# A change to a kernel

A Trainium2 kernel in Tile. Each change is traced through the code before it is run; then its result is given, and at the end why.

## The inputs

From the reference program:

~~~python
D_MODEL = 1024
BATCH = 1
SEQ = 512
DEPTH = 2
N_A = DEPTH // 2
N_B = DEPTH - N_A
CONV_W = 3
HEAD_DIM = 64
N_HEADS = D_MODEL // HEAD_DIM
N_KV_HEADS = 4
GROUP = N_HEADS // N_KV_HEADS
WINDOW = 128
BLOCK = 128
ROT_DIM = HEAD_DIM // 4
ROPE_THETA = 500000.0
D_FF = ((8 * D_MODEL // 3 + 255) // 256) * 256
EPS = 1e-6
NEG = -1e30
kernel_name = "yoco_shortconv_swa_sink_hybrid"
_drawn_inputs = setup_inputs
def setup_inputs(seed: int = 0) -> dict:
    key = jax.random.key(seed)
    ks = jax.random.split(key, 24)
    f32 = jnp.float32
    D, F = D_MODEL, D_FF
    QD = N_HEADS * HEAD_DIM
    KVD = N_KV_HEADS * HEAD_DIM
    def nrm(k, shape, fan_in):
        return jax.random.normal(k, shape, f32) * (fan_in ** -0.5)
    def gain(k, shape):
        return 1.0 + 0.05 * jax.random.normal(k, shape, f32)
    return {
        "x": jax.random.normal(ks[0], (BATCH, SEQ, D), f32),
        "a_pre_norm": gain(ks[1], (N_A, D)),
        "a_w_in": nrm(ks[2], (N_A, D, 3 * D), D),
        "a_conv_w": nrm(ks[3], (N_A, CONV_W, D), CONV_W),
        "a_w_out": nrm(ks[4], (N_A, D, D), D),
        "a_post_norm": gain(ks[5], (N_A, D)),
        "ffn_pre_norm": gain(ks[6], (DEPTH, D)),
        "ffn_w_gate_up": nrm(ks[7], (DEPTH, D, 2 * F), D),
        "ffn_w_down": nrm(ks[8], (DEPTH, F, D), F),
        "ffn_post_norm": gain(ks[9], (DEPTH, D)),
        "kv_norm": gain(ks[10], (D,)),
        "w_kv": nrm(ks[11], (D, 2 * KVD), D),
        "b_pre_norm": gain(ks[12], (N_B, D)),
        "b_w_q": nrm(ks[13], (N_B, D, QD), D),
        "b_sinks": 0.5 * jax.random.normal(ks[14], (N_B, N_HEADS), f32),
        "b_w_o": nrm(ks[15], (N_B, QD, D), QD),
        "b_post_norm": gain(ks[16], (N_B, D)),
    }
def setup_inputs(seed=0):
    import zlib
    import numpy as np
    out = dict(_drawn_inputs(seed))
    spreads = {}
    factors = {'b_sinks': 5.944}
    for name, (base, spread) in spreads.items():
        noise = np.random.default_rng([zlib.crc32(name.encode()), seed]).standard_normal(out[name].shape)
        drawn = base * np.exp(spread * noise) if base else spread * noise
        out[name] = __import__('jax').numpy.asarray(drawn.astype(out[name].dtype))
    for name, factor in factors.items():
        out[name] = (out[name] * factor).astype(out[name].dtype)
    return out
~~~

## The kernel

This version passes the check below.

~~~python
from contextlib import ExitStack
import numpy as np
import concourse.bass as bass
import concourse.tile as tile
from concourse import mybir
from concourse._compat import with_exitstack
from concourse.masks import make_identity
F32 = mybir.dt.float32
F32R = mybir.dt.float32r
AF = mybir.ActivationFunctionType
ALU = mybir.AluOpType
PSUM = bass.MemoryType.PSUM
P = 128
D = 1024
S = 512
KT = D // P
F = 2816
NF = F // P
ROUNDS = [(0, 6), (6, 14), (14, 22)]
TAIL = 4
LEAD = 2
ORDER = (
    "S0 N1- M0 T0 O- P0 Q0 g0 L0 T1 R- P1 E00 L1 E01 K Q1 Z0 W0 T2 P2 L2 S1 z0 M1 T3 W1 P3 H- L3 W2 G N0 Q2 g1 E10 E11 Q3 Z1 W3 z1"
)
STEP = {
    "S": "scores", "M": "maxima", "E": "exponents", "N": "normalise", "T": "turn", "P": "high",
    "L": "low", "W": "weigh", "O": "out", "Q": "project", "R": "rotate", "H": "split",
    "G": "weights", "g": "weights", "Z": "project", "z": "out",
}
HALVES = [(0, 256), (256, 512)]
HALVES_LAST = HALVES
HD = 64
NH = 16
NKV = 4
NB = 4
EPS = 1e-6
G_APRE, G_APOST, G_KV, G_BPRE, G_BPOST = 0, 8, 16, 24, 32
G_FPRE = (40, 48)
G_FPOST = (56, 64)
G_CONV = 72
N_GAIN = 96
@with_exitstack
def yoco_kernel(
    ctx: ExitStack,
    tc: tile.TileContext,
    xT: bass.AP,
    gains: bass.AP,
    sinks: bass.AP,
    tables: bass.AP,
    w_in: bass.AP,
    w_out: bass.AP,
    w_gu: bass.AP,
    w_dn: bass.AP,
    w_k: bass.AP,
    w_v: bass.AP,
    w_q: bass.AP,
    w_o: bass.AP,
    outT: bass.AP,
):
    nc = tc.nc
    E = mybir.EngineType
    const = ctx.enter_context(tc.tile_pool(name="const", bufs=1))
    big = ctx.enter_context(tc.tile_pool(name="big", bufs=45))
    rows_mix = ctx.enter_context(tc.tile_pool(name="rows_mix", bufs=8))
    wraw = ctx.enter_context(tc.tile_pool(name="wraw", bufs=3))
    wsp = ctx.enter_context(tc.tile_pool(name="wsp", bufs=7))
    sqs = ctx.enter_context(tc.tile_pool(name="sqs", bufs=2))
    small = ctx.enter_context(tc.tile_pool(name="small", bufs=3))
    ps_mm = ctx.enter_context(tc.tile_pool(name="ps_mm", bufs=3, space=PSUM))
    ps_sc = ctx.enter_context(tc.tile_pool(name="ps_sc", bufs=2, space=PSUM))
    ps_pt = ctx.enter_context(tc.tile_pool(name="ps_pt", bufs=2, space=PSUM))
    ps_sm = ctx.enter_context(tc.tile_pool(name="ps_sm", bufs=1, space=PSUM))
    VW = (2 * NKV + 1) * HD
    uid = [0]
    def name(s):
        uid[0] += 1
        return f"{s}_{uid[0]}"
    def slot(s, dt=F32, w=S):
        return big.tile([P, w], dt, tag="slot", name=name(s), padded_shape=[P, S])
    turn = [0]
    def bank(s, pool=None):
        if pool is None:
            pool = (ps_mm, ps_sc, ps_pt, ps_mm, ps_sc, ps_pt, ps_mm)[turn[0] % 7]
            turn[0] += 1
        return pool.tile([P, S], F32, tag="bank", name=name(s))
    def mix_rows(s, dt=F32, w=S):
        return rows_mix.tile([P, w], dt, tag="mix", name=name(s), padded_shape=[P, VW])
    ident = const.tile([P, P], F32, name="ident")
    make_identity(nc, ident)
    ones = const.tile([P, P], F32, name="ones")
    nc.vector.memset(ones, 1.0)
    mhalf = const.tile([P, 4], F32, name="mhalf")
    nc.vector.memset(mhalf, -0.5)
    gt = const.tile([P, N_GAIN], F32, name="gt")
    tb = const.tile([P, 2 * S + 2 * P], F32, name="tb")
    snk = const.tile([P, NH], F32, name="snk")
    nsnk = const.tile([P, NH], F32, name="nsnk")
    def g(col, k):
        return gt[:, col + k : col + k + 1]
    def split_weights(src, n=KT * P, raw=None, cuts=None):
        if raw is None:
            raw = wraw.tile([P, KT * P], F32, tag="raw", name=name("raw"))
            nc.sync.dma_start(raw[:, :n], src)
        hi = wsp.tile([P, KT * P], F32R, tag="whi", name=name("whi"))
        lo = wsp.tile([P, KT * P], F32R, tag="wlo", name=name("wlo"))
        cuts = cuts or [0, n]
        for c0, c1 in zip(cuts, cuts[1:]):
            nc.scalar.activation(hi[:, c0:c1], raw[:, c0:c1], AF.Copy)
            nc.vector.tensor_tensor(
                out=lo[:, c0:c1], in0=raw[:, c0:c1], in1=hi[:, c0:c1].bitcast(F32),
                op=ALU.subtract,
            )
        return hi, lo
    def mm3(out, whi, wlo, xhi, xlo, start, stop, **kw):
        nc.tensor.matmul(out, whi, xlo, start=start, stop=False, **kw)
        nc.tensor.matmul(out, whi, xhi, start=False, stop=False, **kw)
        nc.tensor.matmul(out, wlo, xhi, start=False, stop=stop, **kw)
    def split_gain(h, col, k, hi, lo, c0=0, c1=S):
        nc.scalar.activation(hi[:, c0:c1], h[:, c0:c1], AF.Copy, scale=g(col, k))
        nc.vector.scalar_tensor_tensor(
            out=lo[:, c0:c1], in0=h[:, c0:c1], scalar=g(col, k),
            in1=hi[:, c0:c1].bitcast(F32), op0=ALU.mult, op1=ALU.subtract,
        )
    def add_square(acc, src, k, c0, c1, eng):
        if k == KT - 1 and len(acc) > 1:
            nc.scalar.activation(acc[1][:, c0:c1], src, AF.Square)
            return
        acc = acc[0]
        if k == 0:
            nc.scalar.activation(acc[:, c0:c1], src, AF.Square)
            return
        sq = sqs.tile([P, c1 - c0], F32, tag="sq", name=name("sq"), padded_shape=[P, S])
        nc.scalar.activation(sq, src, AF.Square)
        eng.tensor_tensor(out=acc[:, c0:c1], in0=acc[:, c0:c1], in1=sq, op=ALU.add)
    def token_rstd(accs, c0, c1, rc, pre=None):
        b0, b1 = c0 // P, c1 // P
        pc = ps_sm.tile([P, S], F32, tag="sm", name=name("pc"))
        for b in range(b0, b1):
            for i, a in enumerate(accs):
                nc.tensor.matmul(
                    pc[:, b : b + 1], a[:, b * P : (b + 1) * P], ones[:, 0:1],
                    start=i == 0, stop=i == len(accs) - 1,
                )
        v = small.tile([P, 4], F32, tag="v", name=name("v"))
        if pre is None:
            nc.vector.tensor_scalar(
                out=v[:, b0:b1], in0=pc[:, b0:b1], scalar1=1.0 / D, scalar2=EPS,
                op0=ALU.mult, op1=ALU.add,
            )
        else:
            for b in range(b0, b1):
                nc.vector.tensor_scalar(
                    out=v[:, b : b + 1], in0=pc[:, b : b + 1], scalar1=pre[1][:, b : b + 1],
                    scalar2=EPS, op0=ALU.mult, op1=ALU.add,
                )
        nc.gpsimd.tensor_tensor(
            out=rc[:, b0:b1], in0=v[:, b0:b1], in1=mhalf[:, b0:b1], op=ALU.pow
        )
    def token_rows(rc, c0, c1, pre=None):
        pb = ps_sm.tile([P, S], F32, tag="sm", name=name("pb"))
        for b in range(c0 // P, c1 // P):
            dg = small.tile([P, P], F32, tag="dg", name=name("dg"))
            nc.vector.tensor_scalar(
                out=dg, in0=ident, scalar1=rc[:, b : b + 1],
                scalar2=None if pre is None else pre[0][:, b : b + 1],
                op0=ALU.mult, op1=ALU.bypass if pre is None else ALU.mult,
            )
            nc.tensor.matmul(pb[:, b * P : (b + 1) * P], ones, dg, start=True, stop=True)
        return pb
    hs = [const.tile([P, S], F32, name=f"h{k}") for k in range(KT)]
    first = [wraw.tile([P, KT * P], F32, tag="raw", name=name("raw")) for _ in range(3)]
    nc.sync.dma_start(gt, gains)
    nc.sync.dma_start(hs[0], xT[0])
    nc.sync.dma_start(first[0][:, : 2 * P], w_in[0, 0, :, : 2 * P])
    nc.sync.dma_start(first[1][:, : 2 * P], w_in[0, 1, :, : 2 * P])
    nc.sync.dma_start(hs[1], xT[1])
    nc.sync.dma_start(first[0][:, 2 * P :], w_in[0, 0, :, 2 * P :])
    nc.sync.dma_start(hs[2], xT[2])
    nc.sync.dma_start(first[1][:, 2 * P :], w_in[0, 1, :, 2 * P :])
    for k in range(3, KT):
        nc.sync.dma_start(hs[k], xT[k])
    nc.sync.dma_start(first[2], w_in[0, 2])
    nc.scalar.dma_start(tb, tables)
    nc.scalar.dma_start(snk, sinks.partition_broadcast(P))
    nc.vector.tensor_scalar(out=nsnk, in0=snk, scalar1=-1.0, scalar2=None, op0=ALU.mult)
    ctab, stab = tb[:, 0:S], tb[:, S : 2 * S]
    mask = tb[:, 2 * S : 2 * S + 2 * P]
    class Residual:
        def __init__(self, mix, gpost, gpres, pre=None, halves=HALVES):
            self.mix, self.gpost, self.gpres, self.pre = mix, gpost, gpres, pre
            self.halves = halves
            self.acc = [slot("acc"), slot("acc")]
            self.mix_rc = small.tile([P, 4], F32, tag="mrc", name=name("mrc"))
            self.x = [[None] * KT for _ in gpres]
            if gpres:
                self.acch = slot("acch")
                self.cols = small.tile([P, 4], F32, tag="cols", name=name("cols"))
                self.rows = slot("rrow")
        def split(self, n, k, c0, c1):
            if self.x[n][k] is None:
                self.x[n][k] = (slot("xhi", F32R), slot("xlo", F32R))
            split_gain(hs[k], self.gpres[n], k, *self.x[n][k], c0, c1)
        def sums(self, hf):
            token_rstd(self.acc, *self.halves[hf], self.mix_rc, self.pre)
        def factors(self, hf):
            self.pb = token_rows(self.mix_rc, *self.halves[hf], self.pre)
        def update(self, hf, k0, k1):
            c0, c1 = self.halves[hf]
            for k in range(k0, k1):
                m = self.mix[k]
                nc.vector.tensor_tensor(
                    out=m[:, c0:c1], in0=m[:, c0:c1], in1=self.pb[:, c0:c1], op=ALU.mult
                )
                nc.vector.scalar_tensor_tensor(
                    out=hs[k][:, c0:c1], in0=m[:, c0:c1], scalar=g(self.gpost, k),
                    in1=hs[k][:, c0:c1], op0=ALU.mult, op1=ALU.add,
                )
                if self.gpres:
                    self.split(0, k, c0, c1)
                    add_square([self.acch], hs[k][:, c0:c1], k, c0, c1, nc.gpsimd)
                else:
                    (nc.sync, nc.scalar)[k % 2].dma_start(outT[k, :, c0:c1], hs[k][:, c0:c1])
        def others(self):
            for n in range(1, len(self.gpres)):
                for k in range(KT):
                    self.split(n, k, 0, S)
        def next_sums(self, hf):
            token_rstd([self.acch], *HALVES[hf], self.cols)
        def next_rows(self, hf):
            c0, c1 = HALVES[hf]
            pb = token_rows(self.cols, c0, c1)
            nc.scalar.activation(self.rows[:, c0:c1], pb[:, c0:c1], AF.Copy)
        def step(self, hf, k):
            if (hf, k) == (0, 1):
                self.sums(1)
                self.update(0, 6, 8)
            if (hf, k) == (0, 4):
                self.factors(1)
                self.update(1, 0, 8)
            if (hf, k) == (1, 3):
                self.next_sums(0)
            if (hf, k) == (1, 6):
                self.next_rows(0)
    def project(ps, w, x, halves):
        whi, wlo = w
        for c0, c1 in halves:
            for k in range(KT):
                kk = slice(k * P, (k + 1) * P)
                mm3(ps[:, c0:c1], whi[:, kk], wlo[:, kk], x[k][0][:, c0:c1], x[k][1][:, c0:c1],
                    k == 0, k == KT - 1)
    def project_first(pss, ws, x, then):
        for hf, (c0, c1) in enumerate(HALVES):
            for k in range(KT):
                kk = slice(k * P, (k + 1) * P)
                for ps, (whi, wlo) in zip(pss, ws):
                    mm3(ps[:, c0:c1], whi[:, kk], wlo[:, kk],
                        x[k][0][:, c0:c1], x[k][1][:, c0:c1], k == 0, k == KT - 1)
                then(hf, k)
    FULL = [(0, S)]
    xs = [(slot("xhi", F32R), slot("xlo", F32R)) for _ in range(KT)]
    accx = slot("accx")
    split_gain(hs[0], G_APRE, 0, *xs[0])
    cuts = [0, 2 * P, KT * P]
    ws = [split_weights(None, raw=first[t], cuts=cuts if t < 2 else None) for t in range(3)]
    for k in range(KT):
        if k:
            split_gain(hs[k], G_APRE, k, *xs[k])
    for k in range(KT):
        add_square([accx], hs[k], k, 0, S, nc.gpsimd)
    ys = []
    rows = None
    for f in range(KT):
        if f:
            ws = [split_weights(w_in[f, t]) for t in range(3)]
        pc, pu, pb = bank("pc"), bank("pu"), bank("pb")
        if f == 0:
            for k in range(KT):
                kk = slice(k * P, (k + 1) * P)
                for ps, (whi, wlo) in zip((pc, pu), ws):
                    mm3(ps, whi[:, kk], wlo[:, kk], *xs[k], k == 0, k == KT - 1)
            project(pb, ws[2], xs, FULL)
            rows = slot("rrow")
            cols = small.tile([P, 4], F32, tag="cols", name=name("cols"))
            token_rstd([accx], 0, S, cols)
            pr = token_rows(cols, 0, S)
            nc.scalar.activation(rows, pr, AF.Copy)
        else:
            for ps, w in zip((pc, pu, pb), ws):
                project(ps, w, xs, FULL)
        cr = slot("cr")
        nc.vector.tensor_tensor(out=cr, in0=pc, in1=rows, op=ALU.mult)
        ur = slot("ur")
        nc.vector.tensor_tensor(out=ur, in0=pu, in1=rows, op=ALU.mult)
        cu = slot("cu")
        nc.gpsimd.tensor_tensor(out=cu, in0=cr, in1=ur, op=ALU.mult)
        br = slot("br")
        nc.vector.tensor_tensor(out=br, in0=pb, in1=rows, op=ALU.mult)
        t = slot("t")
        nc.vector.tensor_scalar(
            out=t, in0=cu, scalar1=g(G_CONV, 16 + f), scalar2=None, op0=ALU.mult
        )
        for lag, tap in ((1, 1), (2, 0)):
            nc.vector.scalar_tensor_tensor(
                out=t[:, lag:], in0=cu[:, : S - lag], scalar=g(G_CONV, 8 * tap + f),
                in1=t[:, lag:], op0=ALU.mult, op1=ALU.add,
            )
        y = slot("y")
        nc.gpsimd.tensor_tensor(out=y, in0=t, in1=br, op=ALU.mult)
        hi, lo = slot("yhi", F32R), slot("ylo", F32R)
        nc.scalar.activation(hi, y, AF.Copy)
        nc.vector.tensor_tensor(out=lo, in0=y, in1=hi.bitcast(F32), op=ALU.subtract)
        ys.append((hi, lo))
    def finish(part, load, res, ahead):
        ws = {m: load(m) for m in range(KT - TAIL, KT)}
        ready = []
        with tc.manual_schedule(engines={E.PE}):
            for hf, (c0, c1) in enumerate(res.halves):
                for i, m in enumerate(range(KT - TAIL, KT)):
                    with tc.high_priority():
                        part(m, ws[m], c0, c1, nc.vector)
                    if len(ready) < len(ahead) and (hf == 1 or i > 0):
                        ready.append(ahead[len(ready)]())
                    if hf == 1:
                        if i == 0:
                            res.sums(0)
                        else:
                            if i == 1:
                                res.factors(0)
                            res.update(0, 2 * i - 2, 2 * i)
        return ready
    def mixer_out(wsrc, x, res, ahead, add=False):
        n = len(x)
        mix = res.mix
        def load(m):
            if not add:
                mix[m] = mix_rows("mix")
            return split_weights(wsrc(m), n * P)
        def part(m, w, c0, c1, eng):
            ps = bank("pmix")
            for k in range(n):
                kk = slice(k * P, (k + 1) * P)
                mm3(ps[:, c0:c1], w[0][:, kk], w[1][:, kk], x[k][0][:, c0:c1], x[k][1][:, c0:c1],
                    k == 0, k == n - 1)
            mc = mix[m][:, c0:c1]
            if add:
                nc.vector.tensor_tensor(out=mc, in0=ps[:, c0:c1], in1=mc, op=ALU.add)
                add_square(res.acc, mc, m, c0, c1, eng)
            else:
                nc.vector.tensor_copy(mc, ps[:, c0:c1])
                add_square(res.acc, ps[:, c0:c1], m, c0, c1, eng)
        for m in range(KT - TAIL):
            part(m, load(m), 0, S, nc.gpsimd)
        return finish(part, load, res, ahead)
    def first_weights(l):
        return [lambda f=f, j=j: split_weights(w_gu[l, f, j]) for f in range(2) for j in range(2)]
    res = Residual([None] * KT, G_APOST, [G_FPRE[0]])
    ws = mixer_out(lambda m: w_out[m], ys, res, first_weights(0))
    def ffn(l, before, ws, gpres, ahead):
        xs, rows = before.x[0], before.rows
        mix = [None] * KT
        c2 = small.tile([P, 4], F32, tag="c2", name=name("c2"))
        res = Residual(mix, G_FPOST[l], gpres, (before.cols, c2),
                       HALVES if gpres else HALVES_LAST)
        def gate(pg, pu):
            gr = slot("gr")
            nc.vector.tensor_tensor(out=gr, in0=pg, in1=rows, op=ALU.mult)
            sg = slot("sg")
            nc.scalar.activation(sg, gr, AF.Sigmoid)
            nc.gpsimd.tensor_tensor(out=gr, in0=gr, in1=sg, op=ALU.mult)
            a = slot("a")
            nc.vector.tensor_tensor(out=a, in0=pu, in1=gr, op=ALU.mult)
            hi, lo = slot("ahi", F32R), slot("alo", F32R)
            nc.scalar.activation(hi, a, AF.Copy)
            nc.vector.tensor_tensor(out=lo, in0=a, in1=hi.bitcast(F32), op=ALU.subtract)
            acts.append((hi, lo))
        def weights(f):
            return [split_weights(w_gu[l, f, j]) for j in range(2)]
        for rd, (f0, f1) in enumerate(ROUNDS):
            acts = []
            if rd == 0:
                pss = [bank("pgu") for _ in ws]
                with tc.manual_schedule(engines={E.PE}):
                    project_first(pss, ws, xs, before.step)
                    ws = weights(2)
                    more = [bank("pgu") for _ in ws]
                    for i, (ps, w) in enumerate(zip(more, ws)):
                        project(ps, w, xs, [(0, 256)])
                        if i == 0:
                            before.next_sums(1)
                        project(ps, w, xs, [(256, 512)])
                        if i == 0:
                            before.next_rows(1)
                pss += more
                nc.vector.scalar_tensor_tensor(
                    out=c2, in0=before.cols, scalar=1.0 / D, in1=before.cols,
                    op0=ALU.mult, op1=ALU.mult,
                )
                for i in range(0, len(pss), 2):
                    gate(*pss[i : i + 2])
                f0 = 3
            for f in range(f0, f1):
                pss = []
                for w in weights(f):
                    pss.append(bank("pgu"))
                    project(pss[-1], w, xs, FULL)
                gate(*pss)
            f0 = ROUNDS[rd][0]
            final = rd == len(ROUNDS) - 1
            n = f1 - f0
            def load(m):
                return split_weights(w_dn[l, m, :, f0 * P : f1 * P], n * P)
            def part(m, w, c0, c1, eng):
                ps = bank("pdn")
                for k in range(n):
                    kk = slice(k * P, (k + 1) * P)
                    mm3(ps[:, c0:c1], w[0][:, kk], w[1][:, kk],
                        acts[k][0][:, c0:c1], acts[k][1][:, c0:c1], k == 0, k == n - 1)
                if rd == 0:
                    mix[m] = mix_rows("mix")
                    nc.scalar.activation(mix[m], ps, AF.Copy)
                    return
                mc = mix[m][:, c0:c1]
                nc.vector.tensor_tensor(out=mc, in0=ps[:, c0:c1], in1=mc, op=ALU.add)
                if final:
                    add_square(res.acc, mc, m, c0, c1, eng)
            for m in range(KT - (TAIL if final else 0)):
                part(m, load(m), 0, S, nc.gpsimd)
        return res, finish(part, load, res, ahead)
    def kv_weights(src):
        return lambda: split_weights(src)
    res, ws = ffn(0, res, ws, [G_KV, G_BPRE], [
        kv_weights(w_k[0]), kv_weights(w_k[1]),
        kv_weights(w_v[:, 0 : KT * P]), kv_weights(w_v[:, KT * P :])])
    xkv, xq = res.x
    wk, wv = ws[:2], ws[2:]
    pk = [bank("pk", ps_pt) for _ in range(2)]
    pv2 = [bank("pv", ps_sc) for _ in range(2)]
    pv = [pv2[j // 2][:, (j % 2) * 256 : (j % 2 + 1) * 256] for j in range(NB)]
    def values(j, k):
        w = wv[k // 4]
        kk = slice((k % 4) * 256, (k % 4 + 1) * 256)
        tk = slice(j * P, (j + 1) * P)
        mm3(pv[j], xkv[k][0][:, tk], xkv[k][1][:, tk], w[0][:, kk], w[1][:, kk],
            k == 0, k == KT - 1)
    swap = [(i + 8) % 16 if i < 16 else i for i in range(32)]
    def rope(ps, eng):
        sh = slot("sh")
        nc.vector.stream_shuffle(sh, ps, swap)
        a = slot("ra")
        nc.vector.tensor_tensor(out=a, in0=ps, in1=rcos, op=ALU.mult)
        eng.tensor_tensor(out=sh, in0=sh, in1=rsin, op=ALU.mult)
        eng.tensor_tensor(out=a, in0=a, in1=sh, op=ALU.add)
        return a
    def rope_split(a, eng):
        hi, lo = slot("rhi", F32R), slot("rlo", F32R)
        nc.scalar.activation(hi, a, AF.Copy)
        eng.tensor_tensor(out=lo, in0=a, in1=hi.bitcast(F32), op=ALU.subtract)
        return hi, lo
    class Queries:
        def __init__(self, t):
            self.t = t
            self.ps = None
        def weights(self):
            self.w = split_weights(w_q[self.t])
        def project(self, part):
            if part == 0:
                self.ps = bank("pq", ps_mm)
            whi, wlo = self.w
            for k in (2 * part, 2 * part + 1):
                kk = slice(k * P, (k + 1) * P)
                mm3(self.ps, whi[:, kk], wlo[:, kk], *xq[k], k == 0, k == KT - 1)
        def rotate(self, eng=nc.gpsimd):
            self.rot = rope(self.ps, eng)
        def split(self, eng=nc.gpsimd):
            self.hi, self.lo = rope_split(self.rot, eng)
    class Heads:
        def __init__(self, t):
            self.t = t
            self.pss, self.pe, self.sums, self.turned = {}, {}, {}, {}
        def spans(self, half):
            return [(i, slice(i * 256 + (P if half == i == 0 else 0), (i + 1) * 256))
                    for i in range(2)]
        def scores(self, half):
            khi, klo = ks[self.t // 4]
            qhi, qlo = qs[self.t].hi, qs[self.t].lo
            self.pss[half] = pss = [bank("psc", ps_sc) for _ in range(2)]
            for i, cc in self.spans(half):
                n = 2 * half + i
                q = slice(n * P, (n + 1) * P)
                kk = slice(max(n - 1, 0) * P, (n + 1) * P)
                for e in range(2):
                    r = slice(e * HD, (e + 1) * HD)
                    mm3(pss[e][:, cc], qhi[r, q], qlo[r, q], khi[r, kk], klo[r, kk], True, True)
        def maxima(self, half):
            pss = self.pss[half]
            mx = small.tile([P, 2, 2], F32, tag="mx", name=name("mx"))
            self.pe[half] = pe = [slot("s") for _ in range(2)]
            for i, cc in self.spans(half):
                for e in range(2):
                    nc.vector.tensor_tensor_reduce(
                        out=pe[e][:, cc], in0=pss[e][:, cc],
                        in1=mask[:, 256 - (cc.stop - cc.start) :],
                        scale=1.0, scalar=-3e38, op0=ALU.add, op1=ALU.max,
                        accum_out=mx[:, e, i : i + 1],
                    )
            nsk = nsnk[:, 2 * self.t : 2 * self.t + 2].unsqueeze(2).to_broadcast([P, 2, 2])
            nm = small.tile([P, 2, 2], F32, tag="nm", name=name("nm"))
            nc.vector.scalar_tensor_tensor(
                out=nm, in0=mx, scalar=-0.125, in1=nsk, op0=ALU.mult, op1=ALU.min
            )
            se = small.tile([P, 2, 2], F32, tag="se", name=name("se"))
            nc.vector.tensor_tensor(out=se, in0=nm, in1=nsk, op=ALU.subtract)
            self.nm, self.se = nm, se
        def exponents(self, half, i):
            pe, nm, se = self.pe[half], self.nm, self.se
            if i == 0:
                rs = small.tile([P, 2, 2], F32, tag="rs", name=name("rs"))
                nc.scalar.activation(se, se, AF.Exp)
                self.sums[half] = se, rs
            se, rs = self.sums[half]
            cc = self.spans(half)[i][1]
            for e in range(2):
                nc.scalar.activation(
                    pe[e][:, cc], pe[e][:, cc], AF.Exp, bias=nm[:, e, i : i + 1],
                    scale=0.125, accum_out=rs[:, e, i : i + 1],
                )
        def normalise(self, half):
            se, rs = self.sums[half]
            pe = self.pe[half]
            nc.vector.tensor_tensor(out=se, in0=se, in1=rs, op=ALU.add)
            rd = small.tile([P, 2, 2], F32, tag="rd", name=name("rd"))
            nc.vector.reciprocal(out=rd, in_=se)
            for i, cc in self.spans(half):
                for e in range(2):
                    nc.vector.tensor_scalar(
                        out=pe[e][:, cc], in0=pe[e][:, cc], scalar1=rd[:, e, i : i + 1],
                        scalar2=None, op0=ALU.mult,
                    )
        def turn(self, j):
            pt = bank("pt", ps_pt)
            nq = 2 if j < NB - 1 else 1
            for e in range(2):
                for typ in range(nq):
                    n = j + typ
                    c = (n % 2) * 256 + (P if typ == 0 else 0)
                    nc.tensor.transpose(
                        pt[:, (e * nq + typ) * P : (e * nq + typ + 1) * P],
                        self.pe[n // 2][e][:, c : c + P], ident,
                    )
            self.turned[j] = (pt, slot("phi", F32R), slot("plo", F32R), nq)
        def high(self, j):
            pt, phi, plo, nq = self.turned[j]
            nc.scalar.activation(phi[:, : 2 * nq * P], pt[:, : 2 * nq * P], AF.Copy)
        def low(self, j):
            pt, phi, plo, nq = self.turned[j]
            wd = 2 * nq * P
            nc.vector.tensor_tensor(
                out=plo[:, :wd], in0=pt[:, :wd], in1=phi[:, :wd].bitcast(F32), op=ALU.subtract
            )
        def weigh(self, j):
            if j == 0:
                self.po = bank("po", ps_mm)
            hk = 2 * (self.t // 4)
            _, phi, plo, nq = self.turned[j]
            for e in range(2):
                vc = slice((2 * hk + 1 + e) * HD, (2 * hk + 3 + e) * HD)
                pc = slice(e * nq * P, (e + 1) * nq * P)
                mm3(self.po[:, j * P : (j + nq) * P], vt[j][0][:, vc], vt[j][1][:, vc],
                    phi[:, pc], plo[:, pc], j == 0 and e == 0, j == NB - 1 and e == 1,
                    skip_group_check=True)
        def out(self):
            hi, lo = slot("ohi", F32R), slot("olo", F32R)
            nc.scalar.activation(hi, self.po, AF.Copy)
            nc.vector.tensor_tensor(out=lo, in0=self.po, in1=hi.bitcast(F32), op=ALU.subtract)
            at.append((hi, lo))
    EARLY = 4
    mix_o = [None] * KT
    class Early:
        def __init__(self, m):
            self.m = m
        def weights(self):
            self.w = split_weights(w_o[self.m, :, : EARLY * P], EARLY * P)
        def project(self):
            self.ps = bank("pe", ps_mm)
            for k in range(EARLY):
                kk = slice(k * P, (k + 1) * P)
                mm3(self.ps, self.w[0][:, kk], self.w[1][:, kk], *at[k], k == 0, k == EARLY - 1)
        def out(self):
            mix_o[self.m] = slot("mixo")
            nc.scalar.activation(mix_o[self.m], self.ps, AF.Copy)
    cols, rows = res.cols, res.rows
    qs = [Queries(t) for t in range(KT)]
    hp = [Heads(t) for t in range(KT)]
    early = [Early(m) for m in range(KT)]
    at = []
    with tc.manual_schedule(engines={E.PE}):
        for t in range(LEAD):
            qs[t].weights()
        for hf, (c0, c1) in enumerate(HALVES):
            for k in range(KT):
                kk = slice(k * P, (k + 1) * P)
                for ps, (whi, wlo) in zip(pk, wk):
                    mm3(ps[:, c0:c1], whi[:, kk], wlo[:, kk],
                        xkv[k][0][:, c0:c1], xkv[k][1][:, c0:c1], k == 0, k == KT - 1)
                values(2 * hf, k)
                res.step(hf, k)
            if hf == 1:
                res.next_sums(1)
            for k in range(KT):
                values(2 * hf + 1, k)
            if hf == 0:
                res.others()
        res.next_rows(1)
        rcos, rsin = slot("rcos"), slot("rsin")
        nc.vector.tensor_tensor(out=rcos, in0=rows, in1=ctab, op=ALU.mult)
        nc.vector.tensor_tensor(out=rsin, in0=rows, in1=stab, op=ALU.mult)
        ks = [rope_split(rope(pk[0], nc.vector), nc.vector)]
        vt = []
        def value_tiles(j):
            pair = []
            for part in ("vhi", "vlo"):
                v = mix_rows(part, F32R, VW)
                nc.gpsimd.memset(v.bitcast(F32), 0.0)
                pair.append(v)
            rc = cols[:, j : j + 1]
            src = pv[j].rearrange("p (h d) -> p h d", d=HD)
            dst = [v[:, HD:].rearrange("p (h d) -> p h d", d=2 * HD)[:, :, :HD] for v in pair]
            nc.scalar.activation(dst[0], src, AF.Copy, scale=rc)
            nc.vector.scalar_tensor_tensor(
                out=dst[1], in0=src, scalar=rc, in1=dst[0].bitcast(F32),
                op0=ALU.mult, op1=ALU.subtract,
            )
            vt.append(pair)
        for j in range(NB):
            value_tiles(j)
        for t in range(LEAD):
            for part in range(4):
                qs[t].project(part)
            if t < LEAD - 1:
                qs[t].rotate(nc.vector)
                qs[t].split(nc.vector)
        qs[LEAD].weights()
    with tc.manual_schedule(engines={E.PE, E.DVE, E.Activation, E.Pool}):
        for i in range(KT + 2):
            for c in ORDER.split():
                if c == "K":
                    if i == 0:
                        ks.append(rope_split(rope(pk[1], nc.vector), nc.vector))
                    continue
                late = c.endswith("-")
                op, n = c[0], [int(d) for d in c[1:].rstrip("-")]
                t = i - late
                if op in "SMENTPLWO":
                    t -= op in "TPLWO"
                    of = hp
                elif op in "QRH":
                    t += LEAD
                    of = qs
                elif op == "G":
                    t += LEAD + 1
                    of = qs
                else:
                    t = 2 * (t - EARLY - 1) + n.pop(0)
                    of = early
                if 0 <= t < len(of) and not (op in "RH" and t < LEAD - 1):
                    getattr(of[t], STEP[op])(*n)
    res = Residual(mix_o, G_BPOST, [G_FPRE[1]])
    ws = mixer_out(lambda m: w_o[m, :, EARLY * P :], at[EARLY:], res, first_weights(1), add=True)
    res, _ = ffn(1, res, ws, [], [])
    res.sums(1)
    res.update(0, 6, 8)
    res.factors(1)
    res.update(1, 0, 8)
def _lay_out(x, a_pre_norm, a_w_in, a_conv_w, a_w_out, a_post_norm, ffn_pre_norm,
             ffn_w_gate_up, ffn_w_down, ffn_post_norm, kv_norm, w_kv, b_pre_norm, b_w_q,
             b_sinks, b_w_o, b_post_norm):
    c = np.ascontiguousarray
    def cols(v):
        return np.asarray(v).reshape(KT, P).T
    def stationary(w, n):
        w = np.asarray(w)
        k = w.shape[0] // P
        return w.reshape(k, P, n, P).transpose(2, 1, 0, 3).reshape(n, P, k * P)
    heads = np.arange(NH).reshape(NKV // 2, 2, NH // NKV).transpose(0, 2, 1).ravel()
    wq = np.asarray(b_w_q[0]).reshape(D, NH, HD)[:, heads].reshape(D, NH * HD)
    wo = np.asarray(b_w_o[0]).reshape(NH, HD, D)[heads].reshape(NH * HD, D)
    gains = np.concatenate(
        [cols(a_pre_norm[0]), cols(a_post_norm[0]), cols(kv_norm), cols(b_pre_norm[0]),
         cols(b_post_norm[0]), cols(ffn_pre_norm[0]), cols(ffn_pre_norm[1]),
         cols(ffn_post_norm[0]), cols(ffn_post_norm[1])]
        + [cols(a_conv_w[0][i]) for i in range(3)], axis=1)
    half = 8
    inv = np.float32(500000.0) ** (-np.arange(0, 16, 2, dtype=np.float32) / np.float32(16))
    ang = np.arange(S, dtype=np.float32)[None, :] * inv[:, None].astype(np.float32)
    tables = np.zeros((P, 2 * S + 2 * P), np.float32)
    tables[:, :S] = 1.0
    for b in (0, HD):
        tables[b : b + half, :S] = np.cos(ang)
        tables[b + half : b + 2 * half, :S] = np.cos(ang)
        tables[b : b + half, S : 2 * S] = -np.sin(ang)
        tables[b + half : b + 2 * half, S : 2 * S] = np.sin(ang)
    qi, kj = np.arange(P)[:, None], np.arange(2 * P)[None, :]
    diff = P + qi - kj
    tables[:, 2 * S :] = np.where((diff >= 0) & (diff < P), 0.0, -1e30)
    wi = stationary(a_w_in[0], 3 * KT).reshape(3, KT, P, D)
    gu = np.stack([stationary(ffn_w_gate_up[l], 2 * NF).reshape(2, NF, P, D) for l in range(2)])
    kv = np.asarray(w_kv)
    return {
        "xT": c(np.asarray(x)[0].T.reshape(KT, P, S)),
        "gains": c(gains),
        "sinks": c(np.asarray(b_sinks)[0][heads]),
        "tables": tables,
        "w_in": c(wi[[1, 2, 0]].transpose(1, 0, 2, 3)),
        "w_out": c(stationary(a_w_out[0], KT)),
        "w_gu": c(gu.transpose(0, 2, 1, 3, 4)),
        "w_dn": c(np.stack([stationary(ffn_w_down[l], KT) for l in range(2)])),
        "w_k": c(stationary(kv[:, :256], 2)),
        "w_v": c(kv[:, 256:].reshape(KT, P, 256).transpose(1, 0, 2).reshape(P, KT * 256)),
        "w_q": c(stationary(wq, KT)),
        "w_o": c(stationary(wo, KT)),
    }
def kernel(**inputs):
    import concourse.bacc as _bacc
    from concourse.bass_utils import run_bass_kernel_spmd as _run
    nc = _bacc.Bacc("TRN2", target_bir_lowering=False, num_devices=1)
    arrays, args = {}, []
    for n, a in _lay_out(**inputs).items():
        arrays[f"in_{n}_dram"] = a
        args.append(nc.dram_tensor(f"in_{n}_dram", a.shape, mybir.dt.from_np(a.dtype),
                                   kind="ExternalInput").ap())
    args.append(nc.dram_tensor("out_0_dram", (KT, P, S), F32, kind="ExternalOutput").ap())
    with tile.TileContext(nc) as tc:
        yoco_kernel(tc, *args)
    r = _run(nc, [arrays], core_ids=[0])
    return np.ascontiguousarray(r.results[0]["out_0_dram"].reshape(D, S).T)[None]
~~~

## The check

Each version is built for the chip and then run in the instruction-level simulator with its race detector on. The run must end, and the outputs must be finite and agree with the reference within bounds. A version can fail by a data race, a semaphore race, a deadlock, NaN or inf, wrong values, a read of memory that it has not written, or a refusal by the build. The simulator fills memory that was never written with NaN and refuses most reads of bytes that still belong to an earlier tile. Tile gives a tile its slot at its first write; tiles of one tag take their slots in the order in which the code first writes them, while other ready work may be reordered; a deadlock over slots is found when the kernel is built.

## Change 1, to the kernel above

~~~diff
--- before.py
+++ after.py
@@ -59,6 +59,7 @@
 ):
     nc = tc.nc
     E = mybir.EngineType
+    ALL = {E.PE, E.DVE, E.Activation, E.Pool}
     const = ctx.enter_context(tc.tile_pool(name="const", bufs=1))
     big = ctx.enter_context(tc.tile_pool(name="big", bufs=45))
     rows_mix = ctx.enter_context(tc.tile_pool(name="rows_mix", bufs=8))
@@ -191,6 +192,7 @@
             self.halves = halves
             self.acc = [slot("acc"), slot("acc")]
             self.mix_rc = small.tile([P, 4], F32, tag="mrc", name=name("mrc"))
+            self.mix_rows = slot("mrow")
             self.x = [[None] * KT for _ in gpres]
             if gpres:
                 self.acch = slot("acch")
@@ -203,13 +205,15 @@
         def sums(self, hf):
             token_rstd(self.acc, *self.halves[hf], self.mix_rc, self.pre)
         def factors(self, hf):
-            self.pb = token_rows(self.mix_rc, *self.halves[hf], self.pre)
+            c0, c1 = self.halves[hf]
+            pb = token_rows(self.mix_rc, c0, c1, self.pre)
+            nc.scalar.activation(self.mix_rows[:, c0:c1], pb[:, c0:c1], AF.Copy)
         def update(self, hf, k0, k1):
             c0, c1 = self.halves[hf]
             for k in range(k0, k1):
                 m = self.mix[k]
                 nc.vector.tensor_tensor(
-                    out=m[:, c0:c1], in0=m[:, c0:c1], in1=self.pb[:, c0:c1], op=ALU.mult
+                    out=m[:, c0:c1], in0=m[:, c0:c1], in1=self.mix_rows[:, c0:c1], op=ALU.mult
                 )
                 nc.vector.scalar_tensor_tensor(
                     out=hs[k][:, c0:c1], in0=m[:, c0:c1], scalar=g(self.gpost, k),
@@ -233,9 +237,10 @@
         def step(self, hf, k):
             if (hf, k) == (0, 1):
                 self.sums(1)
-                self.update(0, 6, 8)
+                self.update(0, 4, 7)
             if (hf, k) == (0, 4):
                 self.factors(1)
+                self.update(0, 7, 8)
                 self.update(1, 0, 8)
             if (hf, k) == (1, 3):
                 self.next_sums(0)
@@ -310,23 +315,30 @@
         nc.scalar.activation(hi, y, AF.Copy)
         nc.vector.tensor_tensor(out=lo, in0=y, in1=hi.bitcast(F32), op=ALU.subtract)
         ys.append((hi, lo))
-    def finish(part, load, res, ahead):
-        ws = {m: load(m) for m in range(KT - TAIL, KT)}
+    def finish(part, take, load, res, ahead):
+        tail = range(KT - TAIL, KT)
+        ws = {m: load(m) for m in tail}
         ready = []
-        with tc.manual_schedule(engines={E.PE}):
-            for hf, (c0, c1) in enumerate(res.halves):
-                for i, m in enumerate(range(KT - TAIL, KT)):
-                    with tc.high_priority():
-                        part(m, ws[m], c0, c1, nc.vector)
-                    if len(ready) < len(ahead) and (hf == 1 or i > 0):
+        with tc.manual_schedule(engines=ALL):
+            c0, c1 = res.halves[0]
+            for i, m in enumerate(tail):
+                take(m, part(m, ws[m], c0, c1), c0, c1, nc.vector)
+                if i > 0 and len(ready) < len(ahead):
+                    ready.append(ahead[len(ready)]())
+            c0, c1 = res.halves[1]
+            for i, m in enumerate(tail):
+                ps = part(m, ws[m], c0, c1)
+                if i == 1:
+                    res.factors(0)
+                take(m, ps, c0, c1, nc.vector)
+                if i == 0:
+                    res.sums(0)
+                    if len(ready) < len(ahead):
                         ready.append(ahead[len(ready)]())
-                    if hf == 1:
-                        if i == 0:
-                            res.sums(0)
-                        else:
-                            if i == 1:
-                                res.factors(0)
-                            res.update(0, 2 * i - 2, 2 * i)
+                if i == 1:
+                    res.update(0, 0, 2)
+                if i == 2:
+                    res.update(0, 2, 4)
         return ready
     def mixer_out(wsrc, x, res, ahead, add=False):
         n = len(x)
@@ -335,12 +347,14 @@
             if not add:
                 mix[m] = mix_rows("mix")
             return split_weights(wsrc(m), n * P)
-        def part(m, w, c0, c1, eng):
+        def part(m, w, c0, c1):
             ps = bank("pmix")
             for k in range(n):
                 kk = slice(k * P, (k + 1) * P)
                 mm3(ps[:, c0:c1], w[0][:, kk], w[1][:, kk], x[k][0][:, c0:c1], x[k][1][:, c0:c1],
                     k == 0, k == n - 1)
+            return ps
+        def take(m, ps, c0, c1, eng):
             mc = mix[m][:, c0:c1]
             if add:
                 nc.vector.tensor_tensor(out=mc, in0=ps[:, c0:c1], in1=mc, op=ALU.add)
@@ -349,8 +363,8 @@
                 nc.vector.tensor_copy(mc, ps[:, c0:c1])
                 add_square(res.acc, ps[:, c0:c1], m, c0, c1, eng)
         for m in range(KT - TAIL):
-            part(m, load(m), 0, S, nc.gpsimd)
-        return finish(part, load, res, ahead)
+            take(m, part(m, load(m), 0, S), 0, S, nc.gpsimd)
+        return finish(part, take, load, res, ahead)
     def first_weights(l):
         return [lambda f=f, j=j: split_weights(w_gu[l, f, j]) for f in range(2) for j in range(2)]
     res = Residual([None] * KT, G_APOST, [G_FPRE[0]])
@@ -379,7 +393,7 @@
             acts = []
             if rd == 0:
                 pss = [bank("pgu") for _ in ws]
-                with tc.manual_schedule(engines={E.PE}):
+                with tc.manual_schedule(engines=ALL):
                     project_first(pss, ws, xs, before.step)
                     ws = weights(2)
                     more = [bank("pgu") for _ in ws]
@@ -409,12 +423,14 @@
             n = f1 - f0
             def load(m):
                 return split_weights(w_dn[l, m, :, f0 * P : f1 * P], n * P)
-            def part(m, w, c0, c1, eng):
+            def part(m, w, c0, c1):
                 ps = bank("pdn")
                 for k in range(n):
                     kk = slice(k * P, (k + 1) * P)
                     mm3(ps[:, c0:c1], w[0][:, kk], w[1][:, kk],
                         acts[k][0][:, c0:c1], acts[k][1][:, c0:c1], k == 0, k == n - 1)
+                return ps
+            def take(m, ps, c0, c1, eng):
                 if rd == 0:
                     mix[m] = mix_rows("mix")
                     nc.scalar.activation(mix[m], ps, AF.Copy)
@@ -424,8 +440,8 @@
                 if final:
                     add_square(res.acc, mc, m, c0, c1, eng)
             for m in range(KT - (TAIL if final else 0)):
-                part(m, load(m), 0, S, nc.gpsimd)
-        return res, finish(part, load, res, ahead)
+                take(m, part(m, load(m), 0, S), 0, S, nc.gpsimd)
+        return res, finish(part, take, load, res, ahead)
     def kv_weights(src):
         return lambda: split_weights(src)
     res, ws = ffn(0, res, ws, [G_KV, G_BPRE], [
@@ -640,7 +656,7 @@
                 qs[t].rotate(nc.vector)
                 qs[t].split(nc.vector)
         qs[LEAD].weights()
-    with tc.manual_schedule(engines={E.PE, E.DVE, E.Activation, E.Pool}):
+    with tc.manual_schedule(engines=ALL):
         for i in range(KT + 2):
             for c in ORDER.split():
                 if c == "K":
@@ -668,7 +684,7 @@
     ws = mixer_out(lambda m: w_o[m, :, EARLY * P :], at[EARLY:], res, first_weights(1), add=True)
     res, _ = ffn(1, res, ws, [], [])
     res.sums(1)
-    res.update(0, 6, 8)
+    res.update(0, 4, 8)
     res.factors(1)
     res.update(1, 0, 8)
 def _lay_out(x, a_pre_norm, a_w_in, a_conv_w, a_w_out, a_post_norm, ffn_pre_norm,
~~~

### Trace

**Step 1. The hunks, in order.**
- `ALL = {E.PE, E.DVE, E.Activation, E.Pool}` is a new name for the engine set.
- `Residual.__init__` adds `self.mix_rows = slot("mrow")`, one more tile of tag "slot" (pool `big`, 45 slots).
- `factors` now copies the PSUM tile `pb` into `self.mix_rows[:, c0:c1]` on ScalarE. `update` reads that copy instead of `self.pb`.
- `step` splits the first-half updates as 4..7 at (0,1) and 7..8 at (0,4).
- `finish` takes `part` and `take` separately, runs under `ALL`, drops `high_priority`, and updates only tiles 0..4.
- `mixer_out` and `ffn` split their old `part` into `part` (matmuls, returns `ps`) and `take` (evacuation and squares).
- `project_first` and the two extra projections run under `ALL`; the attention block only uses the new name.
- The tail has `res.update(0, 4, 8)`.

**Step 2. Does every tile get updated exactly once per half?**
In `finish`, i=1 runs `res.update(0, 0, 2)` and i=2 runs `res.update(0, 2, 4)`; i=3 runs none. So tiles 0 to 3 are done.
Then `step(0,1)` runs `update(0, 4, 7)` for tiles 4, 5, 6, and `step(0,4)` runs `update(0, 7, 8)` for tile 7, then `update(1, 0, 8)`. The sum is 8 per half.
At the end of the kernel `update(0, 4, 8)` and `update(1, 0, 8)` do the same, so each `outT[k]` half is sent once.

**Step 3. Is an x tile read before it is written?**
`project_first` at hf=0 reads `x[k]` for k=0..7 with `then(hf, k)` after each k. k=0 to 3 come from `finish`. k=4 comes after `step(0,1)`, which wrote 4, 5, 6. k=7 comes after `step(0,4)`, which wrote 7.
At hf=1, k=0 reads columns 256..512, written by `update(1, 0, 8)` at (0,4).
The K/V loop calls `res.step(hf, k)` after the same matmuls; `values(0, k)` uses `x[k]` in the same trip and `values(1, k)` runs after the whole k loop. `res.others()` reads `hs` after both halves are updated. Closed.

**Step 4. Is `mix_rows` written before its reads?**
First half: in `finish` at hf 1, i=1, `res.factors(0)` precedes `take` and `res.update(0, 0, 2)`. The copy covers 0..256, the columns that `token_rows` filled for b=0,1.
Second half: `factors(1)` writes 256..512 before `update(1, 0, 8)`. The call `update(0, 7, 8)` between them reads 0..256, which is still held since the tile is one slot with its last read in `update(1, ...)`.
The attribute `mix_rows` sits on the object, while `mix_rows("mix")` is the closure function; they do not collide.
ScalarE reading PSUM and writing fp32 SBUF is legal, and the PSUM page of the Trainium skill gives ScalarE PSUM reads of any dtype. Copy of fp32 changes no value of weight here.

**Step 5. Sums feeding the factors.**
`sums(0)` at hf 1, i=0 needs the first-half `acc`. All four first-half `take` calls precede it, with m=7 writing `acc[1]` by `if k == KT - 1 and len(acc) > 1`; tiles 0..3 are full-width and earlier.
`sums(1)` is called in `step(0,1)` after `finish`, so second-half squares are all issued. `mix_rc` columns 0,1 and 2,3 are separate.
`acch`: at k=0 it is written by Square and later k add, with k ascending 0..7 across the split calls. `next_sums(0)` at (1,3) follows tile 7. Closed.

**Step 6. Can in-order issue on four engines deadlock on weights?**
In `finish`, four tail pairs are loaded, then `ahead` makes three more at i=1,2,3: seven of 7 `wsp` slots. The fourth is made at hf 1, i=0, after `part(4)` of the second half, which is the last reader of `ws[4]`. ScalarE's write waits for PE matmuls earlier in code, and these wait on a bank freed by earlier `take` calls.
In `project_first`, four pairs are live and `weights(2)` adds two: six. Raw tiles cycle by three, each released by an earlier VectorE subtract, while the loading DMA is on SP, outside the ordered set.

**Step 7. Can PSUM deadlock?**
`bank` cycles seven tiles over 3+2+2. In `finish` each `ps` is taken before the next `part`, except that i=1 places `factors(0)` between `part` and `take`. `factors(0)` uses the `sm` bank, not that rotation, and its PE work needs VectorE `dg`, which needs GpSimd `pow` from `sums(0)`, issued a trip earlier. No later instruction is needed.
In `project_first`, four banks plus two in `more` stay live: six of seven.
The single `sm` bank is written by `pc`, read on VectorE, then by `pb`, read by the ScalarE copy. Before, `pb` was held until the updates; now it is freed by the copy, so `update(0, 4, 7)` after `sums(1)` does not need the old bank. That would have been a cycle: `sums(1)` takes `sm` ahead of reads of the old `pb`. The line `nc.scalar.activation(self.mix_rows[:, c0:c1], pb[:, c0:c1], AF.Copy)` closes it.

**Step 8. Do 45 `big` slots hold the extra one?**
With code-order issue, the live set in code order is what counts.
- Mixer A `finish`: ys 16, x for four tiles 8, acc 2, mrow 1, acch 1: 28. By (0,4), x is 16.
- FFN 0 final `finish`: acts 16, x 8, acc 2, mrow, acch: 28.
- K/V: at (0,4) x 16 plus about 4; after `others` 32 plus acch and rows, and mrow is dead by then.
- Mixer B `finish`: at 8, `mix_o` 8, x 8, acc 2, mrow, acch: 28.
- Convolution and attention peaks fall outside mrow's life, since its slot is taken at the first write in `factors(0)`.
None nears 45.

**Step 9. Smaller queues.**
`sqs` has two buffers: ScalarE's third square waits for an add of two tiles back, on VectorE or GpSimd, earlier in code. `dg` has three buffers, each read by an earlier matmul.
In the last `finish`, odd k issues its output DMA on ScalarE, waiting for VectorE's `hs` write just above it; nothing on VectorE waits on that DMA.
`part` returns `ps` on both definitions, and all `take` calls pass matching m, c0, c1 and eng; round 0 calls `take` with the full width that `mix[m]` is copied from.

**Step 10. Weighing.**
No fault was found. The riskiest new access is `update`'s read of `self.mix_rows[:, c0:c1]`, closed by the copy in `factors`. The remaining doubt is how in-order issue over four engines meets unordered work before each block, but every wait found points backwards in code. The forecast is that the version passes.

Verdict before the run: it passes the check (chance of passing: 90 in 100).

### Result

The version passed the check.

## Why change 1 passed

A near version deadlocked:

~~~text
DeadlockException: Deadlock detected!
Tile raw_352_2063 (needed by I-2064, InstDMACopy from kernel.py::104) is waiting for a slot of tag 'raw' of pool 'wraw' (bufs=3); all of that tag's slots are held by raw_321_1898, raw_324_1904, raw_349_2057.
Tile pc_292_1611 (needed by I-1612, InstMatmult from kernel.py::141) is waiting for a slot of tag 'sm' of pool 'ps_sm' (bufs=1); all of that tag's slots are held by pb_263_1472.
If the tiles on a line above must be live at the same time, raise bufs= for their tag or give some of them another tag.
  line 745, in kernel: with tile.TileContext(nc) as tc:
~~~

From that version to this one:

~~~diff
--- before.py
+++ after.py
@@ -193,4 +193,5 @@
             self.acc = [slot("acc"), slot("acc")]
             self.mix_rc = small.tile([P, 4], F32, tag="mrc", name=name("mrc"))
+            self.mix_rows = slot("mrow")
             self.x = [[None] * KT for _ in gpres]
             if gpres:
@@ -205,5 +206,7 @@
             token_rstd(self.acc, *self.halves[hf], self.mix_rc, self.pre)
         def factors(self, hf):
-            self.pb = token_rows(self.mix_rc, *self.halves[hf], self.pre)
+            c0, c1 = self.halves[hf]
+            pb = token_rows(self.mix_rc, c0, c1, self.pre)
+            nc.scalar.activation(self.mix_rows[:, c0:c1], pb[:, c0:c1], AF.Copy)
         def update(self, hf, k0, k1):
             c0, c1 = self.halves[hf]
@@ -211,5 +214,5 @@
                 m = self.mix[k]
                 nc.vector.tensor_tensor(
-                    out=m[:, c0:c1], in0=m[:, c0:c1], in1=self.pb[:, c0:c1], op=ALU.mult
+                    out=m[:, c0:c1], in0=m[:, c0:c1], in1=self.mix_rows[:, c0:c1], op=ALU.mult
                 )
                 nc.vector.scalar_tensor_tensor(
~~~

The tightest place is `ps_sm`, one bank (`bufs=1`) shared by `pc` and `pb`. `factors(0)` fills `pb` in `finish`, but `step(0, 1)` calls `self.sums(1)`, which writes a new `pc`, before `self.update(0, 4, 7)`. Here `factors` copies `pb` into `self.mix_rows`, so the bank is free after one ScalarE copy that waits on nothing later.

In the near version `update` read `self.pb`. The message shows `pc_292_1611`, needed by a matmul, waiting while `pb_263_1472` holds the bank. These are likely `sums(1)` and `factors(0)` of the first residual; the message does not name the methods. With `engines=ALL`, VectorE keeps code order: the read of `pc` stands ahead of the last reads of `pb`, closing the cycle. The `raw` line is likely a consequence: VectorE subtracts that release raw tiles stand behind.

The kernel before the change also had `sums(1)` ahead of `update(0, 6, 8)` on `self.pb`. There only `E.PE` was fixed in order, so VectorE's updates could move ahead.

The same copy guards `update(0, 7, 8)`, which follows `factors(1)`: the near version would read columns 0 to 256 of a `pb` filled only in 256 to 512 (not run).

The rule comes from the code and message: on an engine whose order is fixed, a slot's last reader must not stand behind work that waits for its next writer.

On a chip. No chip run of this version is shown, and a pass in the simulator leaves that open.

The trace in hindsight. Step 7 decided it: it named the cycle between `sums(1)` and later reads of the old `pb`, and the ScalarE copy that removes it, which is what the near version's message shows. The recounts agree: seven `wsp` pairs in `finish`, six of seven banks in `project_first`, 28 slots in each of the three `finish` calls that step 8 lists (the last one, with `gpres` empty, has no x and no `acch` and needs 19). Step 4 closes the read in `update(0, 7, 8)` but does not say that rebinding `self.pb` would have spoiled it. The result settles, for this build, step 10's doubt about in-order issue meeting unordered work before each block; that doubt rested on no printed line.

To carry over. When a change fixes the order of more engines, check each single-slot PSUM tag for a next write placed ahead of the old tile's remaining reads on those engines; an early copy to SBUF that frees the slot closes this case.
